# A change to a kernel

A Trainium2 kernel in raw Bass. Each change is traced through the code before it is run; then its result is given, and at the end why.

## The inputs

From the reference program:

~~~python
D_MODEL = 1024
BATCH = 1
SEQ = 256
DEPTH = 2
DEC_BATCH = 8
DEC_SEQ = 8
PAST_LEN = 2048
PAGE_SIZE = 128
GM_WIDTH = 1024
GM_GROUPS = 4
GM_GROUP_DIM = GM_WIDTH // GM_GROUPS
GM_CHUNK = 128
HG_HEADS = 8
HG_DK = 128
HG_DV = 128
HG_WIDTH = HG_HEADS * HG_DK
HG_CHUNK = 64
D_FF = 2816
N_EXPERTS = 8
TOP_K = 2
D_FF_EXPERT = 2816
N_DENSE = (DEPTH + 1) // 2
N_MOE = DEPTH // 2
IN_COLS = 2 * GM_WIDTH + 4 * HG_WIDTH + 2 * D_MODEL
EPS = 1e-6
kernel_name = "hybrid_gmlp_hgrn2_decoder_step"
_drawn_inputs = setup_inputs
def setup_inputs(seed: int = 0) -> dict:
    key = jax.random.key(seed)
    ks = jax.random.split(key, 40)
    nrm = lambda k, shape, s: jax.random.normal(k, shape, jnp.float32) * s
    d = D_MODEL
    return {
        "x_prompt": nrm(ks[0], (BATCH, SEQ, d), 1.0),
        "x_sample": nrm(ks[1], (DEC_BATCH, DEC_SEQ, d), 1.0),
        "c_prompt": nrm(ks[2], (BATCH, d), 1.0),
        "c_sample": nrm(ks[3], (DEC_BATCH, d), 1.0),
        "state_hgrn": nrm(ks[4], (DEPTH, DEC_BATCH, HG_HEADS, HG_DK, HG_DV), 0.5),
        "w_in": nrm(ks[5], (DEPTH, d, IN_COLS), d ** -0.5),
        "gm_ln_w": 1.0 + nrm(ks[6], (DEPTH, GM_WIDTH), 0.02),
        "gm_ln_b": nrm(ks[7], (DEPTH, GM_WIDTH), 0.02),
        "gm_ws": nrm(ks[8], (DEPTH, GM_GROUPS, GM_CHUNK, GM_CHUNK), GM_CHUNK ** -0.5),
        "gm_bs": 1.0 + nrm(ks[9], (DEPTH, GM_GROUPS, GM_CHUNK), 0.02),
        "hg_lb_raw": nrm(ks[10], (DEPTH, HG_WIDTH), 0.5),
        "hg_norm_w": 1.0 + nrm(ks[11], (DEPTH, HG_DV), 0.02),
        "w_branch_a": nrm(ks[12], (DEPTH, GM_WIDTH, d), GM_WIDTH ** -0.5),
        "w_branch_b": nrm(ks[13], (DEPTH, HG_WIDTH, d), HG_WIDTH ** -0.5),
        "w_out": nrm(ks[14], (DEPTH, d, d), d ** -0.5),
        "w_ada": nrm(ks[15], (DEPTH, d, 6 * d), 0.5 * d ** -0.5),
        "b_ada": nrm(ks[16], (DEPTH, 6 * d), 0.02),
        "norm_pre_mix": 1.0 + nrm(ks[17], (DEPTH, d), 0.02),
        "norm_post_mix": 1.0 + nrm(ks[18], (DEPTH, d), 0.02),
        "norm_pre_ffn": 1.0 + nrm(ks[19], (DEPTH, d), 0.02),
        "norm_post_ffn": 1.0 + nrm(ks[20], (DEPTH, d), 0.02),
        "w_ffn_gate": nrm(ks[21], (N_DENSE, d, D_FF), d ** -0.5),
        "w_ffn_up": nrm(ks[22], (N_DENSE, d, D_FF), d ** -0.5),
        "w_ffn_down": nrm(ks[23], (N_DENSE, D_FF, d), D_FF ** -0.5),
        "w_router": nrm(ks[24], (N_MOE, d, N_EXPERTS), d ** -0.5),
        "b_router": nrm(ks[25], (N_MOE, N_EXPERTS), 0.01),
        "w_exp_gate": nrm(ks[26], (N_MOE, N_EXPERTS, d, D_FF_EXPERT), d ** -0.5),
        "w_exp_up": nrm(ks[27], (N_MOE, N_EXPERTS, d, D_FF_EXPERT), d ** -0.5),
        "w_exp_down": nrm(ks[28], (N_MOE, N_EXPERTS, D_FF_EXPERT, d), D_FF_EXPERT ** -0.5),
    }
def setup_inputs(seed=0):
    import zlib
    import numpy as np
    out = dict(_drawn_inputs(seed))
    spreads = {}
    factors = {'gm_ln_w': 7.736,
     'gm_ln_b': 8.885,
     'gm_bs': 10.394,
     'hg_norm_w': 3.793,
     'norm_post_mix': 2.731,
     'norm_post_ffn': 3.095,
     'b_router': 2.852}
    for name, (base, spread) in spreads.items():
        noise = np.random.default_rng([zlib.crc32(name.encode()), seed]).standard_normal(out[name].shape)
        drawn = base * np.exp(spread * noise) if base else spread * noise
        out[name] = __import__('jax').numpy.asarray(drawn.astype(out[name].dtype))
    for name, factor in factors.items():
        out[name] = (out[name] * factor).astype(out[name].dtype)
    return out
~~~

## The kernel

This version passes the check below. Parts that the changes do not touch are left out, as marked.

~~~python
from contextlib import ExitStack
import numpy as np
import concourse.bass as bass
from concourse import mybir
F32 = mybir.dt.float32
F32R = mybir.dt.float32r
I32 = mybir.dt.int32
U8 = mybir.dt.uint8
U32 = mybir.dt.uint32
ALU = mybir.AluOpType
ACT = mybir.ActivationFunctionType
AX = mybir.AxisListType
P = 128
D = 1024
# ... lines 15 to 17 left out
TS = NS * LS
T = TP + TS
SEQS = 1 + NS
TT = 3
# ... lines 22 to 24 left out
KF = FF // P
NE = 8
DEPTH = 2
EPS = 1e-6
CW = 256
LEVELS = [1, 2, 4, 8, 16, 32, 64]
ADA_TILES = 6 * KD
EXTRA = 4
JOBS = NE + EXTRA
GROUPS = [(0, 512), (1024, 512), (2048, 384)]
GPAIRS = KD * len(GROUPS)
PAIRS = GPAIRS + KF // 2
HI_RING, RAW_RING = 5, 7
AHEAD = 2
def side_units():
    units = {p: [] for p in range(PAIRS)}
    for d in range(KD):
# ... lines 42 to 48 stand in the diff
        number += len(units[p])
# ... lines 50 to 61 stand in the diff
TURNED = {tile_at(k)[0]: s for units in SIDE.values() for s, what, k in units if what == "turn"}
PARTS = ["f", "q", "v", "i", "u", "g", "A", "ga", "gb", "B", "O"]
COL = {"u": 0, "v": 1024, "q": 2048, "f": 3072, "i": 4096, "g": 5120, "ga": 6144, "gb": 7168}
RIDES = {("ga", 0): [(0, "o", 0), (9, "norm", 0)],
         ("ga", 1): [(0, "o", 1), (4, "within", 0), (9, "norm", 1)],
         ("ga", 2): [(0, "o", 2), (4, "read", 0), (9, "norm", 2), (10, "step", 0), (12, "step", 1)],
         ("ga", 3): [(0, "o", 3), (4, "read", 1), (9, "norm", 3), (10, "step", 2), (12, "step", 3)],
         ("gb", 0): [(0, "read", 2), (4, "step", 4), (6, "step", 5), (8, "read", 3), (12, "step", 6), (14, "step", 7)],
         ("gb", 1): [(0, "read", 4), (4, "step", 8), (6, "step", 9), (8, "read", 5), (12, "step", 10), (14, "step", 11)],
         ("gb", 2): [(0, "read", 6), (4, "read", 7), (8, "spread", 0), (9, "spread", 1), (10, "step", 12), (12, "step", 13),
# ... lines 72 to 84 left out
ADA_GROUPS = [(0, SC1), (0, SH1), (0, G1), (0, SH2), (0, SC2), (0, G2),
# ... lines 86 to 92 left out
def weight_units():
    units, places, ends, rows_at, turn_at = [], {}, {}, {}, {}
# ... lines 95 to 123 left out
C_ID, C_IOTA, C_TRI, C_UPPER, C_SEQ, C_IOTA8, C_N = 0, 128, 256, 384, 512, 520, 528
# ... lines 125 to 144 left out
class Seen:
    def __init__(self, eng):
        self.eng, self.n = eng, {}
    def next(self, sem):
        self.n[id(sem)] = self.n.get(id(sem), 0) + 1
        self.eng.wait_ge(sem, self.n[id(sem)])
# ... lines 151 to 154 left out
    def step(self, ins, sem):
        ins.then_inc(sem, 1)
        self.next(sem)
def build(nc, a, out):
    ctx = ExitStack()
    with ctx:
        sems = {}
        def sem(name):
            if name not in sems:
                sems[name] = ctx.enter_context(nc.semaphore(name))
            return sems[name]
        low = (nc.sbuf_base + 31) // 32 * 32
        def at(name, shape, dt, offset):
            return nc.alloc_sbuf_tensor_at(name, shape, dt, offset=low + offset, align_bytes=16)
        RING = 0
        O_X = 73728
        O_H1 = O_X + 10240
# ... lines 172 to 176 left out
        O_I = O_K + 10240
# ... lines 178 to 183 left out
        SC = at("sc", [P, 2560], F32, RING + 57344)
# ... lines 185 to 191 left out
        X = at("x", [P, KD, T], F32, O_X)
# ... lines 193 to 217 left out
        PAUSE_O = [[O_I, O_I + 4096, O_I + 8192, O_V, O_F, O_F + 4096, O_F + 8192, O_V + 4096],
                   [O_H1, O_H1 + 4096, O_H1 + HLB, O_H1 + HLB + 4096, O_H2, O_H2 + 4096, O_H2 + HLB, O_H2 + HLB + 4096]]
# ... lines 220 to 224 left out
        PRH = at("prh", [P, KF, T], F32R, O_F)
        PRL = at("prl", [P, KF, T], F32R, O_F + 4 * KF * T)
# ... lines 227 to 234 stand in the diff
        GTH = at("gth", [P, KF, P], F32R, O_I)
        GTL = at("gtl", [P, KF, P], F32R, O_I + 11264)
        PM = at("pm", [P, TT, P], F32R, O_I + 22528)
# ... lines 238 to 244 stand in the diff
        YEH = at("yeh", [P, D], F32R, O_R + 10752)
        PTS = at("pts", [P, T], F32R, O_R + 14848)
        SPARE = at("spare", [P, 1], F32, O_R + 2304)
        R0 = O_R + 320
        LG = at("lg", [P, TT, NE], F32, R0)
        TOPV = at("topv", [P, TT, 8], F32, R0 + 96)
        TOPI = at("topi", [P, TT, 8], U32, R0 + 192)
# ... lines 252 to 260 left out
        WJ = at("wj", [P, TT, JOBS + 1], F32, R0 + 1376)
        OH = at("oh", [P, 3, NE], F32, R0 + 1568)
        JT = at("jt", [P, TT, NE], F32, R0 + 1696)
        XI = at("xi", [1, 8], I32, R0 + 1824)
        XF = at("xf", [P, 8], F32, R0 + 1856)
        o = O_M
        CF = at("cf", [P, C_N], F32, o)
# ... lines 268 to 288 left out
        T1 = at("t1", [P, 2, 2, T], F32, o + 13536)
        BGS = at("bgs", [P, T], F32, O_A + 7680)
# ... lines 291 to 296 stand in the diff
        for l in range(DEPTH):
            for p in PARTS:
                src = {"A": a["w_branch_a"], "B": a["w_branch_b"], "O": a["w_out"]}.get(p, a["w_in"])
                wide[l, p] = (src[l].rearrange("(k p) n -> p k n", p=P), COL.get(p, 0))
# ... lines 301 to 308 left out
        ada_made, rows_out, turned = sem("ada_made"), sem("rows_out"), sem("turned")
        aux_in, aux_out = sem("aux_in"), sem("aux_out")
# ... lines 311 to 314 left out
        m_raw = [sem(f"m_raw{n}") for n in range(RAW_RING)]
        m_hi, m_lo, m_used = sem("m_hi"), sem("m_lo"), sem("m_used")
# ... lines 317 to 322 stand in the diff
        def hm_unit(t, k, number):
            n = P if k < 4 else TS
            return t[0:n, k // 2, 512 * (k % 2):512 * (k % 2) + 512], PS[0:n, 4 + number % 2, :]
# ... lines 326 to 333 left out
        mark = {}
        block = ctx.enter_context(nc.Block())
        @block.sync
        def _(sp):
# ... lines 338 to 341 left out
            def load_unit(n):
                kind, what = UNITS[n]
                if kind == "ada":
                    g, k = what
                    l, part = ADA_GROUPS[g]
                    src = ada_src[l][:, k:k + 1, part * D:(part + 1) * D]
                else:
                    c, part = what
                    if GU_BASE <= c < DOWN_BASE:
                        i, j = (c - GU_BASE) // 2, (c - GU_BASE) % 2
                        src = (gate_src, up_src)[j][:, 4 * part:4 * part + 4, i * CW:(i + 1) * CW]
                    elif DOWN_BASE <= c < DOWN_BASE + 4:
                        k = c - DOWN_BASE
                        src = down_src[:, 4 * part:min(4 * part + 4, KF), k * CW:(k + 1) * CW]
                    else:
# ... lines 357 to 359 left out
                        src = w[:, 4 * part:4 * part + 4, c0 + k * CW:c0 + (k + 1) * CW]
                if n >= RAW_UNITS:
                    sp.wait_ge(unit_used, n - RAW_UNITS + 1)
                sp.dma_start(RAW[:, n % RAW_UNITS, 0:unit_columns(n)].rearrange("p (k n) -> p k n", k=src.shape[1]),
                             src).then_inc(raw_in[n % RAW_UNITS], 16)
            last = (ENDS[BASE[0, "gb"] + 3], ENDS[DOWN_BASE - 1], ENDS[BASE[1, "gb"] + 3])
            for n in range(len(UNITS)):
                load_unit(n)
                for s in range(3):
                    first = last[s] + RAW_UNITS - 1
                    if n == first and s != 1:
                        sp.wait_ge(sem("on_made"), s // 2 + 1)
# ... lines 372 to 374 left out
            def load_job(job, e, first=False):
# ... lines 376 to 378 left out
                for n in range(PAIRS):
                    if not (first and n < RAW_RING):
                        sp.wait_ge(m_used, job * PAIRS + (n - RAW_RING + 1))
                    for j in range(2):
                        if n < GPAIRS:
                            (c0, w), k = GROUPS[n // KD], n % KD
                            src = (g, u)[j][:, k:k + 1, c0:c0 + 2 * w]
                        else:
                            w, kf = 512, 2 * (n - GPAIRS) + j
                            src = d[:, kf:kf + 1, :]
                        sp.dma_start(MRAW[:, n % RAW_RING, 2 * w * j:2 * w * (j + 1)].unsqueeze(1),
                                     src).then_inc(m_raw[n % RAW_RING], 16)
            sp.wait_ge(unit_used, len(UNITS))
            sp.wait_ge(psum_out, CHUNKS)
            load_job(0, 0, first=True)
            with sp.Fori(1, NE) as job:
                load_job(job, job)
            sp.wait_ge(sem("routed"), 1)
            extra = sp.value_load(XI[0:1, 4:5], min_val=0, max_val=EXTRA)
            with sp.Fori(0, EXTRA) as k:
                with sp.If(k < extra):
                    e = sp.value_load(XI[0:1, bass.ds(k, 1)], min_val=0, max_val=NE - 1)
                    load_job(k + NE, e)
            for n in range(HI_RING):
# ... lines 403 to 408 stand in the diff
            V = nc.vector
            made_lo = [0]
            def lo_until(n):
                while made_lo[0] < min(n, len(SPLIT)):
# ... lines 413 to 415 left out
                    V.tensor_tensor(WLO[:, u % RAW_UNITS, 0:w], RAW[:, u % RAW_UNITS, 0:w],
                                    WHI[:, h % HI_UNITS, 0:w].bitcast(F32), ALU.subtract).then_inc(lo_made, 1)
                    made_lo[0] += 1
            def modulation(g, bank=7):
# ... lines 420 to 428 left out
                ins.then_inc(ada_made, 1)
# ... lines 430 to 438 left out
            def aux():
                see.next(aux_in)
                x[0] += 1
                return 4 + (x[0] - 1) % 2
            def st(ins):
                see.step(ins, dve_step)
# ... lines 445 to 447 left out
            def stats_dve(n, size, tiles, rows=P):
# ... lines 449 to 453 left out
                see.step(V.reciprocal(RSTD[0:rows, 0:n], RST[0:rows, 0:n]), dve_step if rows == P else sem("heads_rstd"))
# ... lines 455 to 460 left out
            def pre_norm_dve(l, w, shift, scale, parts, with_stats=True, lows=None):
# ... lines 462 to 464 left out
                dve.wait_ge(ada_made, max(made_group(l, shift), made_group(l, scale)))
# ... lines 466 to 596 left out
            for l in range(DEPTH):
# ... lines 598 to 612 left out
                def scores(level, units):
                    for k in range(units):
                        b = aux()
                        if k < 4:
                            src = PS[:, b, :].rearrange("p (h t) -> p h t", h=4)
                            dst = SC[:, k * 512:(k + 1) * 512].rearrange("p (h t) -> p h t", h=4)
                            m = CM[:, level:level + 1, :].broadcast_to([P, 4, P])
                        else:
                            src = PS[0:TS, b, :].rearrange("p (h t) -> p h t", h=8)
                            dst = SC[0:TS, 2048:2560].rearrange("p (h t) -> p h t", h=8)
# ... lines 623 to 625 left out
                def level_scores(n):
                    m = LEVELS[n]
                    for k in range(2):
                        b = aux()
                        src = PS[:, b, :].rearrange("p (h t b i) -> p t h b i", h=4, t=2, i=m)
                        for t in range(2):
                            u = 2 * t + k
                            dst = SC[:, u * 512:(u + 1) * 512].rearrange("p (h b two i) -> p h b two i", h=4, two=2, i=m)
# ... lines 634 to 638 left out
                    if m < LS:
                        b = aux()
                        src = PS[0:TS, b, :].rearrange("p (h b two i) -> p h b two i", h=8, two=2, i=m)
                        dst = SC[0:TS, 2048:2560].rearrange("p (h b two i) -> p h b two i", h=8, two=2, i=m)
# ... lines 643 to 855 left out
                for d in range(0, KD, 2):
                    see.next(sem("h_hi"))
                    V.tensor_tensor(v3(H1L)[:, d:d + 2, :], HT[:, d:d + 2, :], v3(H1H)[:, d:d + 2, :].bitcast(F32),
                                    ALU.subtract).then_inc(sem("o_lo"), 1)
                after(c)
                for k in range(4):
# ... lines 862 to 871 left out
                    see.next(sem("merged_hi"))
# ... lines 873 to 911 left out
            def m_lo_part(job, n):
                w = 4 * GROUPS[n % PAIRS // KD][1] if n % PAIRS < GPAIRS else 2 * D
                dve.wait_ge(m_hi, job * PAIRS + (n + 1))
                V.tensor_tensor(MLO[:, n % RAW_RING, 0:w], MRAW[:, n % RAW_RING, 0:w],
                                MHI[:, n % HI_RING, 0:w].bitcast(F32), ALU.subtract).then_inc(m_lo, 1)
            def choose(job):
# ... lines 918 to 933 stand in the diff
            dve.wait_ge(sem("wr_in"), 32)
            see.next(sem("lg_in"))
            V.tensor_tensor(LG[:, 0:2, :], PS[:, 0, 0:16].rearrange("p (t e) -> p t e", e=8),
                            BR[:, :].unsqueeze(1).broadcast_to([P, 2, NE]), ALU.add)
# ... lines 938 to 945 left out
            V.tensor_tensor(PR[:, :, 0:1], TOPV[:, :, 1:2], TOPV[:, :, 0:1], ALU.subtract).then_inc(sem("top_made"), 1)
            io = CF[:, C_IOTA8:C_IOTA8 + 8].unsqueeze(1).broadcast_to([P, TT, NE])
            V.tensor_tensor(S1[:, :, :], io, TOPF[:, :, 0:1].broadcast_to([P, TT, NE]), ALU.is_equal)
# ... lines 949 to 956 stand in the diff
            st(V.tensor_tensor(PR[:, :, 3:4], PR[:, :, 0:1], PR[:, :, 2:3], ALU.mult))
            V.tensor_tensor(S1[:, :, :], S1[:, :, :], PR[:, :, 2:3].broadcast_to([P, TT, NE]), ALU.mult)
            st(V.tensor_tensor(S2[:, :, :], S2[:, :, :], PR[:, :, 3:4].broadcast_to([P, TT, NE]), ALU.mult))
            st(V.tensor_tensor(WT[:, :, :], S1[:, :, :], S2[:, :, :], ALU.add))
            see.next(sem("pos_in"))
# ... lines 962 to 966 left out
            V.tensor_copy(POSJ[:, :, 0:NE], POS[:, :, :])
            V.tensor_copy(WJ[:, :, 0:NE], WT[:, :, :])
# ... lines 969 to 979 stand in the diff
                elif part <= EXTRA:
                    extra_table(part - 1)
                else:
                    st(V.tensor_copy(XF[:, 4:5], CNT[:, 5, NE - 1:NE]))
                    V.tensor_copy(XI[0:1, 0:5], XF[0:1, 0:5]).then_inc(sem("routed"), 1)
                    see.next(sem("routed"))
            def first_table():
                V.tensor_scalar(CNT[:, 1, :], CNT[:, 0, :], float(P), None, ALU.is_gt)
                st(V.tensor_scalar(CNT[:, 2, :], CNT[:, 0, :], float(2 * P), None, ALU.is_gt))
# ... lines 989 to 1007 left out
            def job_dve(job, first=False):
                for p in range(PAIRS):
# ... lines 1010 to 1020 left out
                    if p == PAIRS - 1:
                        for h in range(2):
                            dve.wait_ge(y_hi, job * 2 + (h + 1))
                            ins = V.scalar_tensor_tensor(YEL[:, 512 * h:512 * h + 512], PS[:, DOWN_BANKS[h], :], SW[:, 0:1],
                                                         YEH[:, 512 * h:512 * h + 512].bitcast(F32),
# ... lines 1026 to 1031 stand in the diff
                            dve.wait_ge(m_aux_in, job * JAUX + (s + 1))
                            V.tensor_tensor(SA[:, k, :], SA[:, k, :], PS[:, bank, 0:T], ALU.add)\
                                .then_inc(m_aux_out, 1)
                        elif what == "turn":
                            f0, nf = tile_at(k)
                            dve.wait_ge(gt_hi, job * 6 + (k + 1))
                            V.tensor_tensor(GTL[:, f0:f0 + nf, :],
                                            PS[:, bank, 0:nf * P].rearrange("p (k n) -> p k n", k=nf),
                                            GTH[:, f0:f0 + nf, :].bitcast(F32), ALU.subtract)\
                                .then_inc(m_aux_out, 1)
                        elif what == "place":
                            dve.wait_ge(m_aux_in, job * JAUX + (s + 1))
# ... lines 1044 to 1050 stand in the diff
                        tables(TABLE_PAIRS[p])
            job_dve(0, first=True)
            with dve.Fori(1, NE) as job:
                job_dve(job)
            dve.wait_ge(sem("routed"), 1)
            extra = dve.value_load(XI[0:1, 4:5], min_val=0, max_val=EXTRA)
            with dve.Fori(0, EXTRA) as k:
# ... lines 1058 to 1063 stand in the diff
                dve.wait_ge(m_aux_in, extra * JAUX + (NE * JAUX + d + 1))
                V.tensor_tensor(SA[:, d, :], SA[:, d, :], PS[:, 4 + d % 2, 0:T], ALU.add).then_inc(m_aux_out, 1)
                if d >= 2:
# ... lines 1067 to 1073 left out
            for t in range(TT):
                dve.wait_ge(sem("y_in"), TT + t + 1)
                n = P if t < 2 else TS
                V.tensor_copy(XTM[0:n, t, 512:1024], PS[0:n, 4 + t, :]).then_inc(sem("y_out"), 1)
        @block.scalar
        def _(act):
            see = Seen(act)
            A = nc.scalar
            made_hi = [0]
            def hi_until(n):
                while made_hi[0] < min(n, len(SPLIT)):
# ... lines 1085 to 1089 left out
                    A.activation(WHI[:, h % HI_UNITS, 0:w], RAW[:, u % RAW_UNITS, 0:w], ACT.Copy).then_inc(hi_made, 1)
                    made_hi[0] += 1
            def rows_done(at_):
                if at_ in ROWS_AT and ROWS_AT[at_][1] == KD - 2:
                    act.wait_ge(unit_used, ROWS_AT[at_][2] + 2)
                    A.activation(ROWS[:, :], PS[:, 7, 0:CW], ACT.Copy).then_inc(rows_out, 1)
# ... lines 1096 to 1099 left out
            def square(src):
                if nsq[0] >= 4:
                    act.wait_ge(sq_used, nsq[0] - 3)
                A.activation(square_slot(nsq[0]), src, ACT.Square).then_inc(sq_made, 1)
# ... lines 1104 to 1107 left out
            def out_chunk(c, k):
# ... lines 1109 to 1114 left out
                if k < 3:
                    A.activation(SA[:, 2 * k:2 * k + 2, :], PS[:, 2 * j:2 * j + 2, 0:T], ACT.Copy).then_inc(psum_out, 1)
                else:
                    see.next(sem("gate_made"))
# ... lines 1119 to 1179 left out
            for l in range(DEPTH):
# ... lines 1181 to 1196 left out
                def mixed_tiles(n):
                    m = LEVELS[n]
                    act.wait_ge(sem("level_made"), 8 * l + n + 1)
                    for t in range(2):
                        src, dst = (x_.rearrange("p h (b two i) -> p h b two i", two=2, i=m)[:, :, :, t]
# ... lines 1202 to 1274 left out
                for k in range(4):
# ... lines 1276 to 1278 left out
                    if k == 2:
                        act.wait_ge(aux_out, mark["read", l, NS - 1])
# ... lines 1281 to 1284 left out
                    if k == 3:
                        act.wait_ge(sem("on_made"), l + 1)
                        act.wait_ge(aux_out, mark["spread", l, 3])
                        for d in range(0, KD, 2):
                            A.activation(v3(H1H)[:, d:d + 2, :], HT[:, d:d + 2, :], ACT.Copy).then_inc(sem("h_hi"), 1)
# ... lines 1290 to 1293 left out
                for k in range(4):
# ... lines 1295 to 1298 left out
                    A.activation(v3(H2H)[:, 2 * k:2 * k + 2, :], SA[:, 2 * k:2 * k + 2, :],
                                 ACT.Copy).then_inc(sem("merged_hi"), 1)
# ... lines 1301 to 1306 left out
                if l == 0:
                    pause_rows(0)
                    states_stored(act, 0)
                    for i in range(11):
                        for j in range(2):
# ... lines 1312 to 1315 left out
                            A.activation(T1[:, j], banks(j), (ACT.Silu, ACT.Copy)[j]).then_inc(psum_out, 1)
                            hi_next(c)
                        act.wait_ge(sem("ffn_prod"), i + 1)
                        A.activation(PRH[:, 2 * i:2 * i + 2, :], T2[:, :, :], ACT.Copy).then_inc(sem("ffn_hi"), 1)
# ... lines 1320 to 1323 left out
                        out_chunk(c, k)
                    square_x(2)
# ... lines 1326 to 1332 stand in the diff
                if n >= HI_RING:
                    act.wait_ge(m_used, job * PAIRS + (n - HI_RING + 1))
# ... lines 1335 to 1342 stand in the diff
            m_hi_part(0, 0)
            m_hi_part(0, 1)
            see.next(sem("top_made"))
            A.activation(PR[:, :, 0:1], PR[:, :, 0:1], ACT.Exp).then_inc(sem("top_exp"), 1)
            hm_high(4)
# ... lines 1348 to 1354 stand in the diff
                for p in range(PAIRS):
                    if p < GPAIRS and p % KD == KD - 1:
# ... lines 1357 to 1361 left out
                    if p == PAIRS - 1:
                        act.wait_ge(m_used, job * PAIRS + PAIRS)
                        for h in range(2):
                            A.activation(YEH[:, 512 * h:512 * h + 512], PS[:, DOWN_BANKS[h], :], ACT.Copy,
                                         scale=SW[:, 0:1]).then_inc(y_hi, 1)
                    m_hi_part(job, p + HI_RING)
                    for s, what, k in SIDE[p]:
                        if what == "turn":
                            f0, nf = tile_at(k)
                            act.wait_ge(m_aux_in, job * JAUX + (s + 1))
# ... lines 1372 to 1379 stand in the diff
            extra = act.value_load(XI[0:1, 4:5], min_val=0, max_val=EXTRA)
            with act.Fori(0, EXTRA) as k:
                with act.If(k < extra):
                    job_act(k + NE)
            for d in range(KD):
                act.wait_ge(m_aux_out, extra * JAUX + (NE * JAUX + AHEAD + d + 1))
                square(SA[:, d, :])
            root(T)
            for t in range(TT):
                n = P if t < 2 else TS
                act.wait_ge(sem("y_in"), t + 1)
                A.activation(XTM[0:n, t, 0:512], PS[0:n, (0, 1, 3)[t], :], ACT.Copy).then_inc(sem("y_out"), 1)
        @block.gpsimd
        def _(pool):
            see = Seen(pool)
            small = sem("small_in")
            pool.dma_start(CF[:, :], a["const_f"]).then_inc(small, 16)
# ... lines 1397 to 1403 left out
            see.step(pool.memset(MARK[:, :], 0.0), sem("mark_zero"))
# ... lines 1405 to 1407 left out
            pool.wait_ge(ada_made, FIRST_GROUPS)
# ... lines 1409 to 1411 left out
            see.next(sem("mask_made"))
            for l in range(DEPTH):
# ... lines 1414 to 1417 left out
                pool.dma_start(LNW[:, :], a["gm_ln_w"][l:l + 1, :].broadcast_to([P, D])).then_inc(sem("ln_in"), 16)
                pool.dma_start(LNB[:, :], a["gm_ln_b"][l:l + 1, :].broadcast_to([P, D])).then_inc(sem("ln_in"), 16)
                pool.dma_start(WSR[:, :, :], a["gm_ws"][l].rearrange("g t s -> t g s")).then_inc(ws_in, 16)
                pool.dma_start(WSRR[:, :, :], a["gm_ws_r"][l].rearrange("g t s -> t g s")).then_inc(ws_in, 16)
                see.next(sem("wsrs_zero"))
# ... lines 1423 to 1427 left out
                see.step(pool.memset(BGS[:, :], 0.0), sem("bs_zero"))
                for g in range(G4):
# ... lines 1430 to 1433 left out
                    pool.dma_start(BGS[32 * g:32 * g + 2, TP:T].rearrange("p (s t) -> p s t", s=NS),
                                   row[:, 0:LS].unsqueeze(1).broadcast_to([2, NS, LS])).then_inc(bs_in, 16)
                see.step(pool.memset(IT[TS:P, 2, :], 0.0), sem("it_zero"))
# ... lines 1437 to 1441 left out
                see.next(sem("v_ready"))
                pool.dma_start(out["v"][l].rearrange("s t d -> (s t) d"), VT[0:TS, 2, :]).then_inc(sem("v_stored"), 16)
                pool.wait_ge(sem("level_made"), 8 * l + 2)
                see.step(pool.memset(KTM[TS:P, 2, :], 0.0), sem("ktm_zero"))
                def load_state(s):
                    t, place = state(s)
# ... lines 1448 to 1451 left out
                    elif s == 3:
                        pool.wait_ge(aux_out, mark["o", l, 3])
                    else:
                        pool.wait_ge(sem(f"st_stored{place}"), 16 * (2 * l + 1))
                    pool.dma_start(t, a["state_hgrn"][l, s].rearrange("h k v -> k h v"))\
                        .then_inc(sem(f"st_in{place}"), 16)
                pool.wait_ge(aux_out, mark["s2", l])
                pool.dma_start(out["sp"][l, 0].rearrange("h k v -> k h v"), ST[:, 1]).then_inc(sem("sp_stored"), 16)
                for s in range(3):
                    load_state(s)
                for s in range(NS):
                    if s + 3 < NS:
                        load_state(s + 3)
                    t, place = state(s)
                    pool.wait_ge(aux_out, mark["st", l, 2 * s + 1])
                    pool.dma_start(out["ss"][l, s].rearrange("h k v -> k h v"), t)\
                        .then_inc(sem(f"st_stored{place}"), 16)
# ... lines 1469 to 1486 stand in the diff
            x = [0]
            counts = {"norms": 0, "sq": 0}
            def aux():
                if x[0] >= 2:
                    pe.wait_ge(aux_out, x[0] - 1)
                x[0] += 1
                return 4 + (x[0] - 1) % 2
            def stat(first, last, n=T, src=None):
# ... lines 1495 to 1510 left out
            def warm(n, bank):
                for _ in range(n):
                    M.matmul(PS[:, bank, 0:T], ONES[:, :], CF[:, 0:T], start=True, stop=True)
# ... lines 1514 to 1521 left out
            def rows_unit(u, k, bank):
                pe.wait_ge(raw_in[u % RAW_UNITS], 16 * (u // RAW_UNITS + 1))
                rows(RAW[:, u % RAW_UNITS, :], k, bank).then_inc(unit_used, 1)
# ... lines 1525 to 1529 left out
            def modulation(c, part):
                if (c, part) in TURN_AT:
                    turn(TURN_AT[c, part], ROWS, 7)
                if (c, part) in ROWS_AT:
                    g, k, u = ROWS_AT[c, part]
                    if k == 0:
                        pe.wait_ge(ada_made, g)
# ... lines 1537 to 1582 left out
            def tokens(parts, l):
                def one(c, j, n):
                    def place(t):
# ... lines 1586 to 1885 left out
            def hm(i):
# ... lines 1887 to 1893 left out
            pe.wait_ge(sem("hs_made"), mark["hs"])
# ... lines 1895 to 1912 left out
            warm(3, 2)
            pe.wait_ge(sem("sel_made"), 1)
            for t in range(TT + 1):
# ... lines 1916 to 1918 left out
                if t < TT:
                    ins = M.matmul(o_, CF[:, C_TRI:C_TRI + P], SEL[:, t, :], start=(t == 0), stop=True)
# ... lines 1921 to 1945 stand in the diff
                    pe.wait_ge(m_lo, job * PAIRS + (p + 1))
                def gate_up(p, halves):
                    g, k, w = p // KD, p % KD, GROUPS[p // KD][1]
                    hi_, lo_ = pair(p)
                    for i in halves:
                        for j in range(2):
                            s = slice((2 * j + i) * w, (2 * j + i + 1) * w)
                            o_ = PS[:, GROUP_BANKS[g][2 * i + j], 0:w]
                            M.matmul(o_, XEH[:, k, :], hi_[:, s], start=(k == 0), stop=False)
# ... lines 1955 to 1964 left out
                for p in range(PAIRS):
# ... lines 1966 to 1970 left out
                    elif p < GPAIRS and p % KD == 1:
# ... lines 1972 to 1974 left out
                        else:
                            pe.wait_ge(y_made, job + 1)
# ... lines 1977 to 1980 left out
                    else:
                        kfs = range(2 * (p - GPAIRS), 2 * (p - GPAIRS) + 2)
                        for kf in kfs:
                            if kf == 0:
                                pe.wait_ge(prod_made, job * 6 + 4)
                            if kf in TURNED:
                                pe.wait_ge(m_aux_out, job * JAUX + (AHEAD + 1 + TURNED[kf]))
# ... lines 1988 to 1999 left out
                    for s, what, k in SIDE[p]:
                        bank = 4 + s % 2
                        pe.wait_ge(m_aux_out, job * JAUX + (AHEAD + s - 1))
                        if what == "combine":
                            pe.wait_ge(y_made, job + 1)
                            ins = combine(k, bank)
                        elif what == "turn":
                            pe.wait_ge(prod_made, job * 6 + (k + 1))
                            for m in range(tile_at(k)[1]):
                                ins = M.transpose(PS[:, bank, m * P:(m + 1) * P], SG[:, k % 2, m * P:(m + 1) * P], ident)
                        elif what == "place":
# ... lines 2011 to 2025 stand in the diff
            extra = pe.value_load(XI[0:1, 4:5], min_val=0, max_val=EXTRA)
# ... lines 2027 to 2033 stand in the diff
                pe.wait_ge(m_aux_out, extra * JAUX + (NE * JAUX + AHEAD + d - 1))
                combine(d, 4 + d % 2).then_inc(m_aux_in, 1)
            stats()
            warm(13, 7)
# ... lines 2038 to 2061 left out
    outs = {name: nc.dram_tensor("out_" + name, shape, F32, kind="ExternalOutput").ap()
            for name, shape in OUTPUTS.items()}
# ... lines 2064 to 2068 left out
~~~

## The check

Each version is built for the chip and then run in the instruction-level simulator with its race detector on. The run must end, and the outputs must be finite and agree with the reference within bounds. A version can fail by a data race, a semaphore race, a deadlock, NaN or inf, wrong values, a read of memory that it has not written, or a refusal by the build. The simulator fills memory that was never written with NaN and refuses most reads of bytes that still belong to an earlier tile. The race detector takes semaphore waits and drains, with what follows from them, as order. Queue order serves between TensorE's matmuls and transposes, except in the row-tile case below; on another engine it does not order a compute instruction's write after an earlier compute instruction's read, whatever the distance. It also counts as data races, when nothing orders them, two engines on one PSUM bank and 32-partition quadrant, reads included; two matmuls from different row tiles of one tiling mode into one bank and quadrant; and two Pool instructions in which different Q7 cores both read or both write the same 16 partitions, the cores being counted from each operand's start partition. A wait on an engine's compute instruction covers its earlier compute instructions. Most reads of SBUF or PSUM bytes last written under another tensor's name are refused, padding included.

## Change 1, to the kernel above

~~~diff
--- before.py
+++ after.py
@@ -42,7 +42,8 @@
         units[d + 2].append(("combine", d))
     for t, p in enumerate((10, 11, 18, 19, 26, 27)):
         units[p].append(("turn", t))
-    units[13] += [("place", 0), ("weigh", 0)]
+    units[13].append(("place", 0))
+    units[16].append(("pick", 0))
     plan, number = {}, 0
     for p in range(PAIRS):
         plan[p] = [(number + i, what, k) for i, (what, k) in enumerate(units[p])]
@@ -50,12 +51,12 @@
     return plan, number
 SIDE, JAUX = side_units()
 assert JAUX % 2 == 0
-GATHERS = {30: 0, 31: 1, 32: 2, 33: 3}
+FILLS = {28: 0, 30: 1}
 HM_ORDER = [4, 5, 0, 2, 1, 3]
 TABLE_PAIRS = {17: 0, 19: 1, 21: 2, 23: 3, 25: 4, 28: 5}
 GROUP_BANKS = [(0, 1, 2, 3), (6, 7, 2, 3), (0, 1, 6, 7)]
 DOWN_BANKS = (2, 3)
-GATHER_BANKS = (0, 1, 6, 7)
+FILL_BANKS = (6, 7)
 def tile_at(t):
     c0, w = GROUPS[t // 2]
     return (c0 + w * (t % 2)) // P, w // P
@@ -227,8 +228,8 @@
         XTM = at("xtm", [P, TT, D], F32, O_I)
         CT = at("ct", [SEQS, D], F32, O_Q)
         VR = at("vr", [P, 2, P], F32, O_K)
-        HMH = at("hmh", [P, TT, D], F32R, O_H1)
-        HML = at("hml", [P, TT, D], F32R, O_H1 + 12288)
+        HMF = at("hmf", [P, TT, D], F32, O_H1)
+        XG = at("xg", [P, D], F32, O_H1 + 12288)
         XEH = at("xeh", [P, KD, P], F32R, O_H1 + 24576)
         XEL = at("xel", [P, KD, P], F32R, O_H1 + 28672)
         HT2 = at("ht2", [P, KD, T], F32, O_I)
@@ -238,7 +239,9 @@
         O_R = RING + 8 * D * RAW_RING
         WR = at("wr", [P, KD, NE], F32, O_R)
         BR = at("br", [P, NE], F32, O_R + 256)
-        WC = at("wc", [P, TT], F32, O_R + 288)
+        WC = at("wc", [P, TT, 2], F32, O_R + 2320)
+        IW = at("iw", [P, 2], F32, O_R + 2352)
+        IDX = at("idx", [P, 1], U32, O_R + 2368)
         SW = at("sw", [P, 1], F32, O_R + 304)
         SG = at("sg", [P, 2, 512], F32, O_R + 2560)
         YEL = at("yel", [P, D], F32R, O_R + 6656)
@@ -291,6 +294,7 @@
         BGSR = at("bgsr", [P, T], F32R, O_A + 8960)
         SECOND = at("second", [P, 1], F32, o + 19296)
         assert low + o + 19300 <= nc.sbuf_usable_end, (low + o + 18656, nc.sbuf_usable_end)
+        HD = nc.dram_tensor("h_rows", [T + 1, D], F32).ap()
         PS = ctx.enter_context(nc.psum_tensor("ps", [P, 8, 512], F32))
         ident = CF[:, C_ID:C_ID + P]
         wide = {}
@@ -317,6 +321,7 @@
         gate_out, prod_made, y_made = sem("gate_out"), sem("prod_made"), sem("y_made")
         m_aux_in, m_aux_out, p_made, gt_hi = sem("m_aux_in"), sem("m_aux_out"), sem("p_made"), sem("gt_hi")
         m_tile, xe_in, xe_out, y_hi = sem("m_tile"), sem("xe_in"), sem("xe_out"), sem("y_hi")
+        xe_hi, idx_made, xg_in, hd_stored = sem("xe_hi"), sem("idx_made"), sem("xg_in"), sem("hd_stored")
         def chunks(base, n, body):
             for k in range(n):
                 body(base + k, k % 2, k)
@@ -403,6 +408,10 @@
                 sp.wait_ge(m_used, extra * PAIRS + (NE * PAIRS + n - RAW_RING + 1))
                 for j in range(2):
                     sp.dma_start(MRAW[:, n, D * j:D * (j + 1)], wg[0, 0:P, 0:D]).then_inc(m_raw[n], 16)
+            sp.wait_ge(sem("y_out"), 2 * TT)
+            sp.dma_start(out["yp"][0].rearrange("(t p) d -> p t d", p=P), XTM[:, 0:2, :]).then_inc(sem("y_stored"), 16)
+            sp.dma_start(out["ys"].rearrange("s t d -> (s t) d"), XTM[0:TS, 2, :]).then_inc(sem("y_stored"), 16)
+            sp.wait_ge(sem("y_stored"), 32)
         @block.vector
         def _(dve):
             see = Seen(dve)
@@ -918,16 +927,15 @@
                 for t in range(TT):
                     V.tensor_scalar(PM[:, t, :], CF[:, C_IOTA:C_IOTA + P], POSJ[:, t, bass.ds(job, 1)], None,
                                     ALU.is_equal)
-                V.tensor_copy(WC[:, :].unsqueeze(2), WJ[:, :, bass.ds(job, 1)]).then_inc(p_made, 1)
+                V.tensor_copy(WC[:, :, 0:1], WJ[:, :, bass.ds(job, 1)]).then_inc(p_made, 1)
+            def picked(src):
+                see.step(V.tensor_copy(IW[:, :], src), sem("iw_made"))
+                V.tensor_copy(IDX[:, :], IW[:, 1:2]).then_inc(idx_made, 1)
+            def low_fill(k, number):
+                dve.wait_ge(xe_hi, number + 1)
+                V.tensor_tensor(XEL[:, 4 * k:4 * k + 4, :], PS[:, FILL_BANKS[k], :].rearrange("p (k n) -> p k n", k=4),
+                                XEH[:, 4 * k:4 * k + 4, :].bitcast(F32), ALU.subtract).then_inc(xe_out, 1)
             mark["hm"] = x[0]
-            def hm_low(i):
-                aux()
-                dst, src = hm_unit(HML, HM_ORDER[i], x[0] - 1)
-                see.next(sem("hm_hi"))
-                V.tensor_tensor(dst, src, hm_unit(HMH, HM_ORDER[i], 0)[0].bitcast(F32), ALU.subtract)\
-                    .then_inc(aux_out, 1)
-            for i in range(4):
-                hm_low(i)
             st(V.memset(LG[:, :, :], 0.0))
             m_lo_part(0, 0)
             m_lo_part(0, 1)
@@ -949,8 +957,11 @@
             st(V.tensor_tensor(S2[:, :, :], io, TOPF[:, :, 1:2].broadcast_to([P, TT, NE]), ALU.is_equal))
             st(V.tensor_tensor(SEL[:, :, :], S1[:, :, :], S2[:, :, :], ALU.add))
             see.step(V.memset(SEL[TS:P, 2, :], 0.0), sem("sel_made"))
-            hm_low(4)
-            hm_low(5)
+            st(V.tensor_tensor(XG[:, 0:P], ident, CF[:, C_IOTA:C_IOTA + P], ALU.mult))
+            st(V.tensor_reduce(IW[:, 1:2], XG[:, 0:P], AX.X, ALU.add))
+            for t in range(TT):
+                ins = V.tensor_scalar(WC[:, t, 1:2], IW[:, 1:2], float(1 + P * t), None, ALU.add)
+            st(ins)
             see.next(sem("top_exp"))
             st(V.tensor_scalar(PR[:, :, 1:2], PR[:, :, 0:1], 1.0, None, ALU.add))
             st(V.reciprocal(PR[:, :, 2:3], PR[:, :, 1:2]))
@@ -969,11 +980,15 @@
             V.memset(POSJ[:, :, JOBS:], -1.0)
             st(V.memset(WJ[:, :, JOBS:], 0.0))
             choose(0)
+            dve.wait_ge(sem("pick_in"), 1)
+            picked(PS[:, 3, 0:2])
             pause_turned(2)
             m_lo_part(0, 2)
             m_lo_part(0, 3)
             dve.wait_ge(m_aux_out, 2)
             V.memset(SW[:, :], 0.0).then_inc(y_made, 1)
+            for k in range(2):
+                low_fill(k, k)
             def tables(part):
                 if part == 0:
                     first_table()
@@ -1026,6 +1041,12 @@
                                                          ALU.mult, ALU.subtract)
                         ins.then_inc(y_made, 1)
                     m_lo_part(job, p + HI_RING - 1)
+                    if p == 0:
+                        dve.wait_ge(sem("iw_made"), 1)
+                        dve.wait_ge(y_made, job + 1)
+                        V.tensor_copy(SW[:, :], IW[:, 0:1])
+                    if p - 1 in FILLS:
+                        low_fill(FILLS[p - 1], job * 2 + (2 + FILLS[p - 1]))
                     for s, what, k in SIDE[p]:
                         bank = 4 + s % 2
                         if what == "combine":
@@ -1044,7 +1065,9 @@
                             V.tensor_copy(PTS[:, :], PS[:, bank, 0:T]).then_inc(m_aux_out, 1)
                         else:
                             dve.wait_ge(m_aux_in, job * JAUX + (s + 1))
-                            V.tensor_copy(SW[:, :], PS[:, bank, 0:1]).then_inc(m_aux_out, 1)
+                            V.tensor_copy(IW[:, :], PS[:, bank, 0:2]).then_inc(m_aux_out, 1)
+                            dve.wait_ge(m_aux_out, job * JAUX + (AHEAD + s + 1))
+                            V.tensor_copy(IDX[:, :], IW[:, 1:2]).then_inc(idx_made, 1)
                     if p == 14:
                         choose(job + 1)
                     if first and p in TABLE_PAIRS:
@@ -1058,6 +1081,8 @@
                 with dve.If(k < extra):
                     job_dve(k + NE)
             dve.wait_ge(m_aux_out, extra * JAUX + (NE * JAUX + AHEAD))
+            dve.wait_ge(xe_out, extra * 2 + (NE * 2 + 2))
+            V.tensor_copy(SPARE[:, 0:1], SW[:, :]).then_inc(idx_made, EXTRA)
             gate_dve(1, 48, G2)
             sq0 = nsq[0]
             for d in range(KD):
@@ -1326,7 +1351,12 @@
             states_stored(act, 1)
             def hm_high(i):
                 act.wait_ge(aux_in, mark["hm"] + i + 1)
-                A.activation(*hm_unit(HMH, HM_ORDER[i], mark["hm"] + i), ACT.Copy).then_inc(sem("hm_hi"), 1)
+                A.activation(*hm_unit(HMF, HM_ORDER[i], mark["hm"] + i), ACT.Copy).then_inc(aux_out, 1)
+                if i in (1, 5):
+                    act.wait_ge(aux_out, mark["hm"] + i + 1)
+                    for t in ((2,), (0, 1))[i // 5]:
+                        n = P if t < 2 else TS
+                        act.dma_start(HD[1 + P * t:1 + P * t + n, :], HMF[0:n, t, :]).then_inc(hd_stored, 16)
             def m_hi_part(job, n):
                 w = 4 * GROUPS[n % PAIRS // KD][1] if n % PAIRS < GPAIRS else 2 * D
                 act.wait_ge(m_raw[n % RAW_RING], job * (32 * (PAIRS // RAW_RING)) + 32 * (n // RAW_RING + 1))
@@ -1335,8 +1365,8 @@
                 A.activation(MHI[:, n % HI_RING, 0:w], MRAW[:, n % RAW_RING, 0:w], ACT.Copy).then_inc(m_hi, 1)
             def gathered(k, number):
                 act.wait_ge(xe_in, number + 1)
-                A.activation((XEH, XEL)[k // 2][:, 4 * (k % 2):4 * (k % 2) + 4, :],
-                             PS[:, GATHER_BANKS[k], :].rearrange("p (k n) -> p k n", k=4), ACT.Copy).then_inc(xe_out, 1)
+                A.activation(XEH[:, 4 * k:4 * k + 4, :],
+                             PS[:, FILL_BANKS[k], :].rearrange("p (k n) -> p k n", k=4), ACT.Copy).then_inc(xe_hi, 1)
             for i in range(4):
                 hm_high(i)
             pause_rows(2)
@@ -1348,7 +1378,7 @@
             hm_high(5)
             for n in range(2, HI_RING):
                 m_hi_part(0, n)
-            for k in range(4):
+            for k in range(2):
                 gathered(k, k)
             def job_act(job):
                 A.activation(SPARE[:, 0:1], ONES[:, 0:1], ACT.Silu)
@@ -1372,8 +1402,8 @@
                             A.activation(GTH[:, f0:f0 + nf, :],
                                          PS[:, 4 + s % 2, 0:nf * P].rearrange("p (k n) -> p k n", k=nf), ACT.Copy)\
                                 .then_inc(gt_hi, 1)
-                    if p in GATHERS:
-                        gathered(GATHERS[p], job * 4 + (4 + GATHERS[p]))
+                    if p in FILLS:
+                        gathered(FILLS[p], job * 2 + (2 + FILLS[p]))
             with act.Fori(0, NE) as job:
                 job_act(job)
             act.wait_ge(sem("routed"), 1)
@@ -1469,18 +1499,21 @@
             pool.wait_ge(unit_used, len(UNITS))
             pool.dma_start(WR[:, :, :], a["w_router"][0].rearrange("(k p) e -> p k e", p=P)).then_inc(sem("wr_in"), 16)
             pool.dma_start(BR[:, :], a["b_router"][0:1, :].broadcast_to([P, NE])).then_inc(sem("wr_in"), 16)
-            for t in (HMH[TS:P, 2, :], HML[TS:P, 2, :]):
-                see.step(pool.memset(t.bitcast(F32), 0.0), sem("hm_zero"))
             for t in (YEH, PTS, YEL):
                 see.step(pool.memset(t[:, :].bitcast(F32), 0.0), sem("pool_step"))
             pool.wait_ge(x_ready, 3 * KD)
             pool.memset(SA[:, :, :], 0.0).then_inc(m_aux_out, 2)
-            pool.wait_ge(sem("y_out"), 2 * TT)
-            pool.dma_start(out["yp"][0].rearrange("(t p) d -> p t d", p=P), XTM[:, 0:2, :]).then_inc(sem("y_stored"), 16)
-            pool.dma_start(out["ys"].rearrange("s t d -> (s t) d"), XTM[0:TS, 2, :]).then_inc(sem("y_stored"), 16)
+            pool.dma_start(HD[0:1, :], YEL[0:1, :].bitcast(F32)).then_inc(sem("zero_row"), 16)
+            pool.wait_ge(sem("zero_row"), 16)
+            pool.wait_ge(hd_stored, 16 * TT)
+            for job in range(NE + EXTRA + 1):
+                if job > NE:
+                    pool.wait_ge(xg_in, 16 * job)
+                pool.wait_ge(idx_made, job + 1)
+                pool.indirect_dma_start(XG[:, :], None, HD, bass.IndirectOffsetOnAxis(IDX[:, 0:1], 0)).then_inc(xg_in, 16)
+            pool.wait_ge(xg_in, 16 * (NE + EXTRA + 1))
             pool.wait_ge(sem("v_stored"), 32)
             states_stored(pool, 1)
-            pool.wait_ge(sem("y_stored"), 32)
         @block.tensor
         def _(pe):
             M = nc.tensor
@@ -1921,25 +1954,28 @@
             ins.then_inc(sem("pos_in"), 1)
             warm(5, 2)
             pe.wait_ge(aux_out, x[0])
-            pe.wait_ge(sem("hm_zero"), 2)
-            def gather(k):
+            def fill(k):
                 for d in range(4):
-                    s = slice((4 * (k % 2) + d) * P, (4 * (k % 2) + d + 1) * P)
-                    for t in range(TT):
-                        ins = M.matmul(PS[:, GATHER_BANKS[k], d * P:(d + 1) * P], (HMH, HML)[k // 2][:, t, s], PM[:, t, :],
-                                       start=(t == 0), stop=(t == TT - 1))
+                    s = slice((4 * k + d) * P, (4 * k + d + 1) * P)
+                    ins = M.transpose(PS[:, FILL_BANKS[k], d * P:(d + 1) * P], XG[:, s], ident)
                 ins.then_inc(xe_in, 1)
+            def pick(out_):
+                for t in range(TT):
+                    ins = M.matmul(out_, PM[:, t, :].bitcast(F32), WC[:, t, :], start=(t == 0), stop=(t == TT - 1))
+                return ins
             def combine(d, bank):
                 o_, s = PS[:, bank, 0:T], slice(d * P, (d + 1) * P)
                 M.matmul(o_, YEH[:, s], PTS[:, :], start=True, stop=False)
                 return M.matmul(o_, YEL[:, s], PTS[:, :], start=False, stop=True)
             pe.wait_ge(p_made, 1)
-            for k in range(4):
-                if k == 3:
-                    pe.wait_ge(ada_made, len(ADA_GROUPS))
-                gather(k)
+            pick(PS[:, 3, 0:2]).then_inc(sem("pick_in"), 1)
+            pe.wait_ge(ada_made, len(ADA_GROUPS))
+            warm(8, 2)
+            pe.wait_ge(xg_in, 16)
+            for k in range(2):
+                fill(k)
             def job_pe(job):
-                pe.wait_ge(xe_out, job * 4 + 4)
+                pe.wait_ge(xe_out, job * 2 + 2)
                 def pair(p):
                     return MHI[:, p % HI_RING, :], MLO[:, p % RAW_RING, :]
                 def lo_ready(p):
@@ -2011,15 +2047,14 @@
                             for t in range(TT):
                                 ins = M.transpose(PS[:, bank, t * P:(t + 1) * P], PM[:, t, :].bitcast(F32), ident)
                         else:
-                            for t in range(TT):
-                                ins = M.matmul(PS[:, bank, 0:1], PM[:, t, :].bitcast(F32), WC[:, t:t + 1],
-                                               start=(t == 0), stop=(t == TT - 1))
+                            pe.wait_ge(p_made, job + 2)
+                            ins = pick(PS[:, bank, 0:2])
                         ins.then_inc(m_aux_in, 1)
-                    if p in GATHERS:
-                        if GATHERS[p] == 0:
-                            pe.wait_ge(p_made, job + 2)
+                    if p in FILLS:
+                        if FILLS[p] == 0:
+                            pe.wait_ge(xg_in, job * 16 + 32)
                             pe.wait_ge(prod_made, job * 6 + 6)
-                        gather(GATHERS[p])
+                        fill(FILLS[p])
             with pe.Fori(0, NE) as job:
                 job_pe(job)
             pe.wait_ge(sem("routed"), 1)
@@ -2027,7 +2062,7 @@
             with pe.Fori(0, EXTRA) as k:
                 with pe.If(k < extra):
                     job_pe(k + NE)
-            pe.wait_ge(xe_out, extra * 4 + (NE * 4 + 4))
+            pe.wait_ge(xe_out, extra * 2 + (NE * 2 + 2))
             warm(4, 7)
             pe.wait_ge(y_made, extra + (NE + 1))
             for d in range(KD):
~~~

### Trace

1. Hunks in order.
- side_units: "weigh" at pair 13 becomes "pick" at pair 16. JAUX stays 8+6+1+1 = 16.
- `FILLS = {28: 0, 30: 1}` and `FILL_BANKS = (6, 7)` replace the four gathers.
- HMH/HML become HMF (O_H1) and XG (O_H1+12288, 4096 bytes a partition).
- WC grows to [P, TT, 2] at O_R+2320. IW at +2352 and IDX at +2368 are new.
- DRAM tensor HD [T+1, D]. Semaphores xe_hi, idx_made, xg_in, hd_stored.
- SP takes over the y stores.
- DVE: `choose` writes WC[:, :, 0:1]. `picked` and `low_fill` are new, `hm_low` goes, WC[:, t, 1:2] gets row numbers.
- DVE job: SW copy at p == 0, `low_fill` at p-1 in FILLS, IW and IDX written at "pick". After the jobs, idx_made += EXTRA.
- ACT: `hm_high` writes HMF, increments aux_out and stores to HD. `gathered` writes XEH and increments xe_hi.
- Pool: hm_zero memsets go. A zero row goes into HD, then 13 indirect DMAs into XG.
- PE: `fill` transposes XG, `pick` multiplies PM by WC, and the xe_out counts are halved.

2. Space. SPARE covers O_R+2304..2308, WC 2320..2344, IW 2352..2360, IDX 2368..2372. R0 = O_R+320, so XF ends at 320+1856+32 = 2208, and SG starts at 2560. XG ends at O_H1+16384, below XEH at 24576. None of these overlap one another.

3. Side numbering. Combines are s=0..7 at p=2..9, turns s=8, 9 at p=10, 11, place s=10 at p=13, pick s=11 at p=16 (bank 5), and turns s=12..15 at p=18, 19, 26, 27. PAIRS = 24+11 = 35. `choose(job + 1)` runs at p == 14, and PE waits `p_made >= job + 2` at p=16, so the pick reads the new PM and WC. Does `choose(job+2)` overwrite them early? It follows DVE's wait on m_aux_in for the pick, which covers those matmuls.

4. aux_out with `hm_low` removed. DVE's `aux()` calls went with it, so DVE's x[0] and its aux_in tally stop at mark["hm"]. ACT now gives the six increments, one per `hm_high(i)`, and PE's `pe.wait_ge(aux_out, x[0])` is met by them. `act.wait_ge(aux_out, mark["hm"] + i + 1)` at i=1 covers HM_ORDER 4, 5 (tile 2), and at i=5 all six units, before the HD stores. hd_stored reaches 16+32 = 48 = `16 * TT`. Whether `pause_turned` uses DVE's `aux()` is in lines left out.

5. HD zero row. `pool.dma_start(HD[0:1, :], YEL[0:1, :]...)` follows the YEL memset stepped on pool_step. DVE's first YEL write is at p=34 of job 0, behind PE's `xg_in >= 16`, which follows `pool.wait_ge(sem("zero_row"), 16)`. Indices are 0 for empty slots and 1+token otherwise, at most 320, inside T+1 = 321 rows. DVE's scratch use of XG[:, 0:P] is stepped by `st` before idx_made=1.

6. xg_in and XG. Pool trip 0 waits idx_made>=1 (from `picked`) and brings xg_in to 16. Trip 1 waits idx_made>=2, from job 0's pick at p=16. That pick follows PE's `fill(0)`, `fill(1)` in TensorE queue order, and DVE waited m_aux_in on it, so the XG reads are complete. PE's `xg_in >= 16` came before, so only one gather is in flight. Trip j+1 is read at job j, p=28, through `job * 16 + 32`. IDX is rewritten at job j+1's pick, behind PE's wait on that gather.

7. Tail of the pool loop. DVE gives 1 + 8 + extra increments, then +4. With extra=0 the count is 9 after job 7 and 13 after the final copy. Trips 9..12 need 10..13 and each waits `xg_in >= 16 * job`. The jump is behind `xe_out >= extra * 2 + 18`, so XG is no longer read. With extra=4 the count reaches 13 through picks alone. No wait stays unmet. The 4 rides on a compute instruction; the Trainium skill's "Trainium Kernel Development and Optimization" lists compute increments as 1, while the passing code already carries `then_inc(m_aux_out, 2)`, so the legality of 4 is not settled by the printed lines.

8. Banks 6, 7 in the fills. Group 2 uses banks (0, 1, 6, 7), and `prod_made >= job * 6 + 6` precedes `fill(0)` at p=28. ACT reads bank 6 after xe_in, and DVE reads it after xe_hi, so the two readers are ordered. `fill(1)` uses bank 7, a different bank. The next job opens with `xe_out >= job * 2 + 2`. The XEH/XEL writes follow xe_in, which follows the gate and up matmuls of p<24 on PE.

9. Bank 3, first pick. DVE reads PS[:, 3, 0:2] after pick_in. The next PE write to bank 3 is in job 0, behind xe_out from `low_fill`, which follows the stepped copy. `warm(8, 2)` stays in bank 2.

10. SW copy at p == 0, against earlier accesses. Job 0: the memset of SW increments y_made to 1, and `y_made >= job + 1` waits on it. IW was written under iw_made, and the copy waits on that. Job j: DVE's YEL reads of SW end in y_made, and ACT's reads are covered by `dve.wait_ge(y_hi, ...)` before them. IW from job j-1's pick was waited on through m_aux_out. The reads at p=34 come after the m_aux_out self-wait at p=16, which covers the earlier copy.

11. IW rewrite at p=16 against earlier DVE reads of IW. `V.tensor_copy(SW[:, :], IW[:, 0:1])` has no increment. Does DVE itself know it complete before `V.tensor_copy(IW[:, :], PS[:, bank, 0:2])`? Queue order does not count. The write waits `m_aux_in >= job*16 + 12`. PE's pick waited `m_aux_out >= job*16 + 2 + 11 - 1 = job*16 + 12`. With the pool's initial 2, that is DVE's s=9 turn at p=11, issued after the SW copy at p=0. PE also waited `p_made >= job + 2`, from p=14. A wait on a DVE instruction covers the earlier ones, so the chain orders the write after the SW read and after the previous IDX copy.

12. WC[:, :, 0:1] and PM in `choose(0)` write different bytes from WC[:, t, 1:2], and those were stepped by `st(ins)`. IW[:, 1:2] was read by those tensor_scalars, stepped, before `picked` rewrites it.

13. Final `V.tensor_copy(SPARE[:, 0:1], SW[:, :])`. ACT writes SPARE at the start of `job_act`. The xe_out chain runs through xe_hi, which comes from a later ACT instruction of the last job, so that write is covered. SW was last written at p=0, covered by the xe_out wait.

14. Values. SW at p=34 of job j must hold job j's weights. IW holds the pick of job j at p=0 of job j (from `picked` or from job j-1's p=16), and it is copied there. The index is a matmul with one-hot PM in fp32 and is then cast to U32; integers up to 320 are representable. XEH is the F32R copy of the transposed rows and XEL the remainder. Rows TS:P of HMF tile 2 are no longer read, so the lost memset is harmless. PM rows for padded tokens depend on POSJ lines left out, and WC there is finite.

15. Leftover gathers into XG after the last job run until Pool's final `xg_in` wait. Is O_H1+12288.. touched then? PAUSE_O[1] lies over O_H1, but `pause_turned(2)` comes right after `picked`, which releases gather 0 into XG. Which bytes `pause_rows(2)` and `pause_turned(2)` use is in lines left out; the old HML occupied those bytes at that time, which points elsewhere.

16. Weighing. Every printed new access has an ordering line. The riskiest is the IW rewrite after the unsignalled SW copy, closed through `pe.wait_ge(p_made, job + 2)` and m_aux_in. Remaining doubts are the idx_made jump of 4 with several gathers on xg_in, and the build's acceptance of the indirect DMA. The forecast is a pass.

Verdict before the run: it passes the check (chance of passing: 57 in 100).

### Result

The version passed the check. It also gave the right result on a Trainium2 chip.

## Why change 1 passed

A near version failed with a data race:

~~~text
RaceCondition: Single-core race (core 0)
WRITE(xg_112) without proper synchronization with prior op WRITE(xg_112) that updates xg_in to 176, but this WRITE only waited on xg_in >= 160. Both are SDMA packets (numbered per (queue, engine) ring, over the whole run, in the order their producers registered them): prior is packets on SWDGE queue 0 (qPoolDynamic) engines 0,1,2,3,4,5,6,7,8,9,10,11,12,13,14,15 (#106 on engine 0); current is packets on SWDGE queue 0 (qPoolDynamic) engines 0,1,2,3,4,5,6,7,8,9,10,11,12,13,14,15 (#107 on engine 0): same ring (engine 0), but no packet from #106 up to (not including) #107 carries DMB or WB, and a b [cut]
[cut]
~~~

From that version to this one:

~~~diff
--- before.py
+++ after.py
@@ -1508,4 +1508,6 @@
             pool.wait_ge(hd_stored, 16 * TT)
             for job in range(NE + EXTRA + 1):
+                if job > NE:
+                    pool.wait_ge(xg_in, 16 * job)
                 pool.wait_ge(idx_made, job + 1)
                 pool.indirect_dma_start(XG[:, :], None, HD, bass.IndirectOffsetOnAxis(IDX[:, 0:1], 0)).then_inc(xg_in, 16)
~~~

The weakest place is the tail of the Pool loop. It issues `NE + EXTRA + 1` = 13 gathers, all writing XG. While jobs run, each gather is released by one `idx_made` increment from a pick, which lies behind PE's wait on the previous gather. After the last job, `then_inc(idx_made, EXTRA)` releases all remaining trips at once, and `idx_made` no longer separates them. `if job > NE: pool.wait_ge(xg_in, 16 * job)` makes each of trips 9 to 12 wait for the full completion count of the one before.

The near version lacks these two lines. Trip j raises xg_in to 16·(j+1), so the prior write (176) is trip 10 and the current one is likely trip 11. It knew only 160, trip 9's count, which PE's `job * 16 + 32` reaches at job 8 and passes on through xe_out. One extra job therefore likely ran. With the lines, trip 11 waits for 176.

The rule stands in the message: the same ring gives no order between two writes where no packet between the two carries DMB or WB. The Trainium skill's "DMA: Bandwidth & Descriptors" agrees that a later descriptor may finish writing before an earlier one, and that only the completion semaphore orders DMAs. No printed line reads the leftover gathers; the near version on a chip is not run.

The trace in hindsight. Step 7 held the deciding line, "each waits `xg_in >= 16 * job`", but tested it only for unmet waits and for reads of XG, not as the order between successive writes of XG. Step 16 ranked the IW rewrite as riskiest and left "several gathers on xg_in" as a doubt, although that wait keeps the leftover gathers one at a time. The result settles the increment of 4 on a compute instruction, the build's acceptance of the indirect DMA, and the index through the fp32 matmul. Steps 4, 14 and 15 rested partly on left-out lines; step 15's placement of the pause buffers was a guess.

To carry over. When one multi-count increment releases the remaining trips of a loop of DMAs into one buffer, check that each trip waits for the previous DMA's full completion count, even where the data is never read. The same queue does not order the writes.
